# A change to a kernel

A Trainium2 kernel in raw Bass. Each change is traced through the code before it is run; then its result is given, and at the end why.

## The inputs

From the reference program:

~~~python
D_MODEL = 1024
BATCH = 1
SEQ = 512
DEPTH = 2
H_ATTN = 8
D_ATTN = 64
ATTN_QK = H_ATTN * 2 * D_ATTN
ATTN_V = H_ATTN * 2 * D_ATTN
Q_BLOCK = 128
N_BUCKETS = 32
MAX_DISTANCE = 128
H_MLSTM = 4
DK_MLSTM = 128
DV_MLSTM = 256
MLSTM_QK = H_MLSTM * DK_MLSTM
MLSTM_V = H_MLSTM * DV_MLSTM
N_MLSTM_GATES = 4
CONV_WIDTH = 3
MLSTM_CHUNK = 64
D_FF = ((8 * D_MODEL // 3 + 255) // 256) * 256
EPS = 1e-6
SPLIT_SIZES = (ATTN_QK, ATTN_QK, ATTN_V, MLSTM_QK, MLSTM_QK, MLSTM_V, MLSTM_V,
               N_MLSTM_GATES * H_MLSTM, D_MODEL, D_MODEL)
D_IN = 2 * ATTN_QK + ATTN_V + 2 * MLSTM_QK + 2 * MLSTM_V + N_MLSTM_GATES * H_MLSTM + 2 * D_MODEL
kernel_name = 'hybrid_diffattn_mlstm_encoder'
_drawn_inputs = setup_inputs
def setup_inputs(seed: int = 0) -> dict:
    key = jax.random.key(seed)
    ks = jax.random.split(key, 24)
    nrm = jax.random.normal
    D = D_MODEL
    def gain(k, n):
        return 1.0 + 0.05 * nrm(k, (DEPTH, n), jnp.float32)
    ib = 0.1 * nrm(ks[13], (DEPTH, 2, H_MLSTM), jnp.float32)
    fb = jnp.linspace(3.0, 6.0, H_MLSTM, dtype=jnp.float32) + 0.1 * nrm(ks[14], (DEPTH, 2, H_MLSTM), jnp.float32)
    return {
        'x': nrm(ks[0], (BATCH, SEQ, D), jnp.float32),
        'rel_bias': 0.5 * nrm(ks[1], (N_BUCKETS, H_ATTN), jnp.float32),
        'ln_mix_pre': gain(ks[2], D),
        'ln_mix_post': gain(ks[3], D),
        'ln_ffn_pre': gain(ks[4], D),
        'ln_ffn_post': gain(ks[5], D),
        'w_in': nrm(ks[6], (DEPTH, D, D_IN), jnp.float32) * D ** -0.5,
        'lambda_q1': 0.1 * nrm(ks[7], (DEPTH, D_ATTN), jnp.float32),
        'lambda_k1': 0.1 * nrm(ks[8], (DEPTH, D_ATTN), jnp.float32),
        'lambda_q2': 0.1 * nrm(ks[9], (DEPTH, D_ATTN), jnp.float32),
        'lambda_k2': 0.1 * nrm(ks[10], (DEPTH, D_ATTN), jnp.float32),
        'attn_subln': gain(ks[11], 2 * D_ATTN),
        'mlstm_conv': nrm(ks[12], (DEPTH, CONV_WIDTH, 2 * MLSTM_QK), jnp.float32) * CONV_WIDTH ** -0.5,
        'mlstm_gate_bias': jnp.concatenate([ib, fb], axis=1),
        'mlstm_norm': gain(ks[15], MLSTM_V),
        'w_branch_attn': nrm(ks[16], (DEPTH, ATTN_V, D), jnp.float32) * ATTN_V ** -0.5,
        'w_branch_mlstm': nrm(ks[17], (DEPTH, MLSTM_V, D), jnp.float32) * MLSTM_V ** -0.5,
        'w_out': nrm(ks[18], (DEPTH, D, D), jnp.float32) * D ** -0.5,
        'w_gate_up': nrm(ks[19], (DEPTH, D, 2 * D_FF), jnp.float32) * D ** -0.5,
        'w_down': nrm(ks[20], (DEPTH, D_FF, D), jnp.float32) * D_FF ** -0.5,
    }
def setup_inputs(seed=0):
    import zlib
    import numpy as np
    out = dict(_drawn_inputs(seed))
    spreads = {}
    factors = {'lambda_q2': 3.392}
    for name, (base, spread) in spreads.items():
        noise = np.random.default_rng([zlib.crc32(name.encode()), seed]).standard_normal(out[name].shape)
        drawn = base * np.exp(spread * noise) if base else spread * noise
        out[name] = __import__('jax').numpy.asarray(drawn.astype(out[name].dtype))
    for name, factor in factors.items():
        out[name] = (out[name] * factor).astype(out[name].dtype)
    return out
~~~

## The kernel

This version passes the check below. Parts that the changes do not touch are left out, as marked.

~~~python
import math
from contextlib import ExitStack, contextmanager
import concourse.bass as bass
from concourse import mybir
F32 = mybir.dt.float32
F32R = mybir.dt.float32r
ALU = mybir.AluOpType
ACT = mybir.ActivationFunctionType
P = 128
D = 1024
T = 512
KC = D // P
TB = T // P
HA = 8
DA = 64
HM = 4
DK = 128
DV = 256
DFF = 2816
FC = DFF // P
# ... lines 21 to 24 left out
U_GATE = 0
U_ATT = U_GATE + 2
U_MLSTM = U_ATT + 3 * HA
U_MERGE = U_MLSTM + 6 * HM
# ... lines 29 to 34 stand in the diff
C_MIX_PRE, C_MIX_POST, C_FFN_PRE, C_FFN_POST = 0, 8, 16, 24
C_HEAD = 32
C_SUBLN = C_HEAD + 8 * HM
C_BIAS_I, C_BIAS_F = C_SUBLN + 1, C_SUBLN + 2
C_LQ1, C_LQ2, C_LK1, C_LK2 = C_SUBLN + 3, C_SUBLN + 4, C_SUBLN + 5, C_SUBLN + 6
C_LAM_INIT, C_ONE_MINUS = C_SUBLN + 7, C_SUBLN + 8
SMALL = C_SUBLN + 9
TOEP = T + T - P
TOEP_SIZE = (P + 1) * 2 * T
class Count:
    def __init__(self):
        self.base, self.k = 0, 0
    def next(self, n=1):
        self.k += n
        return self.base + self.k
    def now(self):
        return self.base + self.k
@contextmanager
def loop(eng, n, per):
    with eng.Fori(0, n) as i:
        starts = {}
        for c, k in per.items():
            starts[c] = c.base, c.k
            c.base, c.k = c.now() + i * k, 0
        yield i
        assert all(c.k == k for c, k in per.items()), [(c.k, k) for c, k in per.items()]
    for c, k in per.items():
        c.base, c.k = starts[c][0], starts[c][1] + n * k
def hybrid_encoder(nc, depth, x_in, stream, small_in, rel_in, onehot_in, rows_dram, toep_dram, out):
    ctx = ExitStack()
    with ctx:
        sem = lambda name: ctx.enter_context(nc.semaphore(name))
        free = [nc.sbuf_base + (-nc.sbuf_base) % 64]
        def place(name, shape, dt, at=None):
# ... lines 69 to 79 left out
        ones = new("ones", [P, T])
# ... lines 81 to 86 left out
        small = new("small", [P, SMALL])
        lam = new("lam", [P, 8])
# ... lines 89 to 93 left out
        h_hi = new("h_hi", [P, KC, T], F32R)
        h_lo = new("h_lo", [P, KC, T], F32R)
        y, _ = place("y", [P, KC, T], F32, h_at)
        sq = [new(f"sq{i}", [P, T]) for i in range(2)]
        hf = [new(f"hf{i}", [P, T]) for i in range(3)]
        rinv = new("rinv", [P, T])
        acc = hf[2]
# ... lines 101 to 117 left out
        at = m_at
# ... lines 119 to 134 left out
        at = work_at
# ... lines 136 to 140 left out
        at = work_at
# ... lines 142 to 149 left out
        qm, at = place("qm", [P, T], F32, at)
        km, at = place("km", [P, T], F32, at)
        vm_t = []
        for i in range(2):
            t_, _ = place(f"vm_t{i}", [P, T], F32, masked_at + i * T * 4)
            vm_t.append(t_)
        vm, at = place("vm", [P, TB, DV + 1], F32, at)
# ... lines 157 to 160 left out
        hm, at = place("hm", [P, TB, DV], F32, at)
        hp, at = place("hp", [P, 8], F32, at)
        hg, at = place("hg", [P, 2, 2, TB], F32, at)
        sel, at = place("sel", [P, 2, P], F32, at)
        dn, at = place("dn", [P, 4, TB], F32, at)
        assert at <= nc.sbuf_usable_end, at
        free[0] = max(free[0], at)
        at = work_at
        g_hi, at = place("g_hi", [P, KC, T], F32R, at)
        g_lo, at = place("g_lo", [P, KC, T], F32R, at)
# ... lines 171 to 176 left out
        f_hi, at = place("f_hi", [P, FC, T], F32R, mix_at)
        f_lo, at = place("f_lo", [P, FC, T], F32R, at)
# ... lines 179 to 182 left out
        pf, at = place("pf", [P, T], F32, at)
        assert at <= nc.sbuf_usable_end, at
        onehot, at = place("onehot", [N_BUCKETS, 2 * T], F32, work_at)
        relt, at = place("relt", [N_BUCKETS, HA], F32, at)
        rows, _ = place("rows", [HA, 2 * T], F32, rows_at)
        pj = [ctx.enter_context(nc.psum_tensor(f"pj{i}", [P, T], F32)) for i in range(2)]
        sc = [ctx.enter_context(nc.psum_tensor(f"sc{i}", [P, T], F32)) for i in range(2)]
        tp = [ctx.enter_context(nc.psum_tensor(f"tp{i}", [P, T], F32)) for i in range(2)]
        oa = ctx.enter_context(nc.psum_tensor("oa", [P, T], F32))
        mi = ctx.enter_context(nc.psum_tensor("mi", [P, T], F32))
# ... lines 193 to 200 left out
        s_mi_free = sem("mi_free")
# ... lines 202 to 207 left out
        s_x = sem("x_chunk_ready")
# ... lines 209 to 215 left out
        s_dve = sem("dve_chain")
        s_pool = sem("pool_chain")
        s_lam_in = sem("lambda_products_ready")
        s_lam_sum = sem("lambda_sums_ready")
        s_lam_exp = sem("lambda_exps_ready")
# ... lines 221 to 236 left out
        s_at = sem("a_t_ready")
# ... lines 238 to 263 left out
        s_ff = sem("ffn_chunk_ready")
        s_y = sem("y_ready")
        s_sqy = sem("output_square_ready")
        s_sqacc = sem("output_square_added")
        s_acc = sem("output_squares_ready")
        s_accsum = sem("output_squares_summed")
# ... lines 270 to 274 left out
        def _(sp):
# ... lines 276 to 288 left out
        def _(pool):
# ... lines 290 to 292 left out
            pool.memset(ones[:], 1.0).then_inc(s_const, 1)
# ... lines 294 to 304 left out
            def split(i, s):
# ... lines 306 to 311 left out
                pool.tensor_tensor(w_hi[b][:], raw[s][:], zero[:].to_broadcast([P, D]), ALU.add).then_inc(s_hi, 1)
                pool.wait_ge(s_hi, n * RAW_SLOTS + (s + 1))
                pool.tensor_tensor(w_lo[b][:], raw[s][:], w_hi[b][:].bitcast(F32), ALU.subtract).then_inc(s_split, 1)
# ... lines 315 to 320 left out
        def _(pe):
            pj_use = [Count(), Count()]
            sc_use = [Count(), Count()]
            tp_use = [Count(), Count()]
            oa_use, mi_use = Count(), Count()
# ... lines 326 to 332 stand in the diff
            pe.wait_ge(s_in, 64)
            for i in range(2):
                pe.wait_ge(s_sc_free[i], sc_use[i].next())
                mm = pe.matmul(sc[i][0:HA, :], relt[:], onehot[:, i * T:(i + 1) * T], start=True, stop=True)
                mm.then_inc(s_rel, 1)
            def block_product(bank, b, k, hi, lo, kk, first, last):
                w = slice(k * P, (k + 1) * P)
                pe.matmul(pj[bank][:], w_hi[b][:, w], hi[:, kk, :], start=first, stop=False)
                pe.matmul(pj[bank][:], w_hi[b][:, w], lo[:, kk, :], start=False, stop=False)
                return pe.matmul(pj[bank][:], w_lo[b][:, w], hi[:, kk, :], start=False, stop=last)
            def product(l, u, uoff, bank, hi, lo, blocks, k0=0, first=True, last=True, at_chunk=None, chunk0=0):
                b = u % 2
                pe.wait_ge(s_split, l * UNITS + uoff + (u + 1))
                for k in range(blocks):
                    for work in (at_chunk or {}).get(chunk0 + k, ()):
                        work()
                    mm = block_product(bank, b, k, hi, lo, k0 + k, first and k == 0, last and k == blocks - 1)
                mm.then_inc(s_unit[b], 1)
            def tile(l, u, hi, lo, uoff=0, at_chunk=None, chunk0=0):
                pe.wait_ge(s_pj_free[u % 2], pj_use[u % 2].next())
                product(l, u, uoff, u % 2, hi, lo, KC, at_chunk=at_chunk, chunk0=chunk0)
            def tile_pair(l, u):
                for d in range(2):
                    pe.wait_ge(s_pj_free[d], pj_use[d].next())
                    pe.wait_ge(s_split, l * UNITS + (u + d + 1))
                for k in range(KC):
                    pe.wait_ge(s_h, hn.next())
                    for d in range(2):
                        mm = block_product(d, d, k, h_hi, h_lo, k, k == 0, k == KC - 1)
                        if k == KC - 1:
                            mm.then_inc(s_unit[d], 1)
            def sum_square(k):
                if k == 0:
                    pe.wait_ge(s_mi_free, mi_use.next())
                pe.wait_ge(s_sq, sqn.next())
                pe.matmul(mi[:], ones[:, 0:P], sq[k % 2][:], start=k == 0, stop=k == KC - 1).then_inc(s_squsd, 1)
# ... lines 369 to 375 stand in the diff
            tpi = [0]
            def transpose4(srcs, done):
                b = tpi[0] % 2
                tpi[0] += 1
                pe.wait_ge(s_tp_free[b], tp_use[b].next())
                for j, src in enumerate(srcs):
                    mm = pe.transpose(tp[b][:, j * P:(j + 1) * P], src, ident[:])
                mm.then_inc(done, 1)
            def taken(bank):
                pe.wait_ge(s_pj_free[bank], pj_use[bank].now() + 1)
            def v_transpose(h):
                taken(h % 2)
                transpose4([v_t[:, j * P:(j + 1) * P] for j in range(TB)], s_vtr)
            def scores(p, qb):
                for c in range(2):
                    pe.wait_ge(s_sc_free[c], sc_use[c].next())
                    q = q_hl[p][:, c, qb * P:(qb + 1) * P]
                    pe.matmul(sc[c][:], q, k_hh[p][:, c, :], start=True, stop=False)
                    pe.matmul(sc[c][:], q, k_l0[p][:, c, :], start=False, stop=True).then_inc(s_sc, 1)
            def a_transpose(kb):
                if kb == 0:
                    pe.wait_ge(s_a, an.next(TB))
                transpose4([s_tile[2 * qb][:, kb * P:(kb + 1) * P] for qb in range(TB)], s_atr)
            def values(p, kb):
                if kb == 0:
                    pe.wait_ge(s_vtok, vtokn.next())
                    pe.wait_ge(s_oa_free, oa_use.next())
                pe.wait_ge(s_at, atn.next())
                mm = pe.matmul(oa[:], v_tok[p][:, kb, :], a_t[kb][:], start=kb == 0, stop=kb == TB - 1)
                if kb == TB - 1:
                    mm.then_inc(s_pv, 1)
            def head_sum():
                pe.wait_ge(s_sqa, sqan.next())
                pe.wait_ge(s_mi_free, mi_use.next())
                pe.matmul(mi[:], ones[:, 0:P], sqa[:], start=True, stop=True).then_inc(s_ssa, 1)
            def step(l, h, hoff=0, before=True):
                p = h % 2
                at = {3: [lambda: v_transpose(h)]}
                for qb in range(TB):
                    at.setdefault(8 + 4 * qb, []).append(lambda qb=qb: scores(p, qb))
                if before:
                    for kb in range(TB):
                        at.setdefault(4 + kb, []).append(lambda kb=kb: a_transpose(kb))
                        at.setdefault(6 + kb, []).append(lambda kb=kb: values(1 - p, kb))
                    at[14] = [head_sum]
# ... lines 421 to 430 stand in the diff
                         oa_use: 2, mi_use: 2, hparn: 1, qmn: 1, vmtokn: 2, amn: 1, hnn: 1}
            per_layer = {pj_use[0]: 71, pj_use[1]: 71,
# ... lines 433 to 448 stand in the diff
                    pe.wait_ge(s_ready, cnt.next())
                    for j in range(TB):
                        mm = pe.transpose(sc[i][:, j * P:(j + 1) * P], src[:, j * P:(j + 1) * P], ident[:])
                    mm.then_inc(s_gtr, 1)
                step(l, 0, before=False)
                with loop(pe, HA // 2 - 1, per_pair) as i:
                    step(l, 1, i * 2)
                    step(l, 2, i * 2)
                step(l, HA - 1)
                for kb in range(TB):
                    a_transpose(kb)
# ... lines 460 to 468 stand in the diff
                        pe.matmul(bank[:], sel[:, d, :], neg_m[:], start=True, stop=True).then_inc(s_bc, 1)
                    for j in range(2, 4):
                        tile(l, U_MLSTM + j, h_hi, h_lo, h * 6)
                    for e in range(2):
                        pe.wait_ge(s_tp_free[e], tp_use[e].next())
                        taken(e)
                        for j in range(TB):
# ... lines 476 to 478 left out
                    for jb in range(TB):
# ... lines 480 to 482 left out
                    tile(l, U_MLSTM + 4, h_hi, h_lo, h * 6)
                    pe.wait_ge(s_am, amn.next())
                    pe.wait_ge(s_vmtok, vmtokn.next(2))
                    for tb in range(TB):
                        pair = [(oa, s_oa_free, oa_use), (mi, s_mi_free, mi_use)] if tb % 2 == 0 else \
                            [(tp[0], s_tp_free[0], tp_use[0]), (tp[1], s_tp_free[1], tp_use[1])]
                        for d, (bank, s_free, use) in enumerate(pair):
                            pe.wait_ge(s_free, use.next())
                            js = range(tb + 1) if d == 0 else range(tb, TB)
                            for jb in js:
                                mm = pe.matmul(bank[:, 0:DV + 1], d_tile[4 * d + jb][:, tb * P:(tb + 1) * P],
# ... lines 494 to 505 stand in the diff
                    tile(l, U_MERGE + 1, h_hi, h_lo, i * 4)
                    pe.wait_ge(s_mo, mon.now())
                    tile(l, U_MERGE + 2, a_hi, a_lo, i * 4)
                    tile(l, U_MERGE + 3, m_hi, m_lo, i * 4)
                pe.wait_ge(s_mg, mgn.next(8))
                for j in range(KC):
                    tile(l, U_OUT + j, g_hi, g_lo)
                sum_output()
                for k in range(KC):
                    sum_square(k)
                tile_pair(l, U_FFN)
# ... lines 517 to 528 stand in the diff
            chain = Count()
            def link(ins):
                ins.then_inc(s_act, 1)
                act.wait_ge(s_act, chain.next())
            squsd, xn, hfn, lamn, gfmn, vtrn, maxn, atrn, pvn, ssan, rfn = (Count() for _ in range(11))
            sqaccn, accsumn = Count(), Count()
            hparn, bcn, maskn, cvn, vmtrn, hmn, mon, mgn, ffn, yn = (Count() for _ in range(10))
# ... lines 536 to 540 left out
            for i in range(2):
                act.wait_ge(s_rel, i + 1)
                link(act.activation(rows[:, i * T:(i + 1) * T], sc[i][0:HA, :], ACT.Copy))
                act.sem_inc(s_sc_free[i], 1)
            act.sem_inc(s_rows, 1)
            def log_exp_table():
                act.preload_act_table_set("natural_log_exp_and_others")
            def square(src, k):
                if k >= 2:
                    act.wait_ge(s_squsd, squsd.now() + (k - 1))
                act.activation(sq[k % 2][:], src, ACT.Square).then_inc(s_sq, 1)
            def rinv_from_mi(width, ready):
                link(act.activation(rinv[:], mi[:], ACT.Ln, scale=1.0 / width, bias=eps[:]))
                act.sem_inc(s_mi_free, 1)
                act.activation(rinv[:], rinv[:], ACT.Exp, scale=-0.5).then_inc(ready, 1)
            def norm_before():
                for k in range(KC):
                    act.wait_ge(s_x, xn.next())
                    square(x[:, k, :], k)
                act.wait_ge(s_squsd, squsd.next(KC))
                rinv_from_mi(D, s_rinv)
                for k in range(KC):
                    act.wait_ge(s_hf, hfn.next())
                    act.activation(h_hi[:, k, :], hf[k % 3][:], ACT.Copy).then_inc(s_hhi, 1)
            def norm_after():
                log_exp_table()
                for j in range(KC):
                    act.wait_ge(s_y, yn.next())
# ... lines 569 to 575 stand in the diff
                act.wait_ge(s_unit[u % 2], unit(l, u, extra))
                ins = act.activation(dst, pj[u % 2][:], func, scale=scale, bias=bias_ap)
                if done is None:
                    ins.then_inc(s_pj_free[u % 2], 1)
                else:
                    link(ins)
                    act.sem_inc(s_pj_free[u % 2], 1)
                    act.sem_inc(done, 1)
# ... lines 584 to 587 left out
            def from_tp(dst, done, cnt, s_full):
# ... lines 589 to 592 left out
                act.sem_inc(s_tp_free[b], 1)
                act.sem_inc(done, 1)
            lanes = [slice(c * DA, (c + 1) * DA) for c in range(2)]
            def q_high(l, h, extra):
                u = U_ATT + 3 * h
                act.wait_ge(s_unit[u % 2], unit(l, u, extra))
                for c, r in enumerate(lanes):
                    last = act.activation(q_hl[h % 2][r, c, :], pj[u % 2][r, :], ACT.Copy, scale=DA ** -0.5)
                last.then_inc(s_qkhi, 1)
            def k_high(l, h, extra):
                u = U_ATT + 3 * h + 1
                act.wait_ge(s_unit[u % 2], unit(l, u, extra))
                for c, r in enumerate(lanes):
                    for dst in lanes:
                        last = act.activation(k_hh[h % 2][dst, c, :], pj[u % 2][r, :], ACT.Copy)
                last.then_inc(s_qkhi, 1)
            def v_out(l, h, extra):
                evac(l, U_ATT + 3 * h + 2, extra, v_t[:])
            def v_tokens(p):
# ... lines 612 to 632 stand in the diff
                act.wait_ge(s_toep, 16 * HA)
                load_bias(0, 0, 0)
                k_high(l, 0, 0)
                v_out(l, 0, 0)
                def step(h, pairs=0, before=True):
                    p = h % 2
                    def exp(t):
                        act.wait_ge(s_max, maxn.next())
                        act.activation(s_tile[t][:], s_tile[t][:], ACT.Exp, bias=stat[:, 1, t:t + 1],
                                       accum_out=stat[:, 2, t:t + 1]).then_inc(s_exp, 1)
                    if h < HA - 1:
# ... lines 644 to 680 left out
                with loop(act, HM, per_mlstm) as h:
                    for qk in (qm, km):
                        act.wait_ge(s_cv, cvn.next())
                        last = act.activation(qk[:], qk[:], ACT.Silu)
                    last.then_inc(s_qm, 1)
                    log_exp_table()
                    act.wait_ge(s_hpar, hparn.next())
                    for d in range(2):
                        act.wait_ge(s_bc, bcn.next())
                        act.wait_ge(s_mask, maskn.next())
                        for jb in range(TB):
# ... lines 692 to 697 left out
                            last = act.activation(tile_[:, me], masked[d][:, jb, :], ACT.Exp, bias=b)
                        link(last)
                        act.sem_inc(s_tp_free[d], 1)
                        act.sem_inc(s_dexp, 1)
                    evac(l, U_MLSTM + 2, h * 3, vm_t[0][:])
                    evac(l, U_MLSTM + 3, h * 3, vm_t[1][:])
                    for e in range(2):
# ... lines 705 to 707 left out
                        act.sem_inc(s_tp_free[e], 1)
                        act.sem_inc(s_vmtok, 1)
                    evac(l, U_MLSTM + 4, h * 3, sig_o[0][:], func=ACT.Sigmoid)
                    log_exp_table()
                    for tb in range(TB):
                        act.wait_ge(s_hm, hmn.next())
                        last = act.activation(sq[tb // 2][:, tb % 2 * DV:(tb % 2 + 1) * DV], hm[:, tb, :], ACT.Square, accum_out=dn[:, 2, tb:tb + 1])
                    link(last)
                    link(act.activation(dn[:, 2, :], dn[:, 2, :], ACT.Ln, scale=1.0 / DV, bias=eps[:]))
                    act.activation(dn[:, 3, :], dn[:, 2, :], ACT.Exp, scale=-0.5).then_inc(s_rm, 1)
                    evac(l, U_MLSTM + 5, h * 3, sig_o[1][:], s_so, ACT.Sigmoid)
                    act.wait_ge(s_mo, mon.next(2))
                with loop(act, KC, {mgn: 1}) as i:
                    for j, dst in enumerate((sga, sgm)):
                        act.wait_ge(s_unit[j], unit(l, U_MERGE + j, i * 2))
                        act.activation(dst[:], pj[j][:], ACT.Sigmoid).then_inc(s_sg, 1)
# ... lines 724 to 729 stand in the diff
                    act.wait_ge(s_ff, ffn.next())
                norm_after()
            act.wait_ge(s_x, xn.next(KC))
            act.dma_start(out.rearrange("(k p) t -> p k t", p=P), x[:]).then_inc(s_out, 16)
            act.wait_ge(s_out, 16)
        @block.vector
        def _(dve):
            chain = Count()
            def link(ins):
# ... lines 739 to 745 stand in the diff
            def at(t_, i):
                return t_[:, bass.ds(i, 1), :].rearrange("p a t -> p (a t)")
            def norm_before(g):
                dve.wait_ge(s_rinv, rinvn.next())
                def low(k):
                    dve.wait_ge(s_hhi, hhin.next())
                    dve.tensor_tensor(h_lo[:, k, :], hf[k % 3][:], h_hi[:, k, :].bitcast(F32),
                                      ALU.subtract).then_inc(s_h, 1)
                for k in range(KC):
                    if k >= 3:
                        dve.wait_ge(s_h, hn.next())
                    dve.scalar_tensor_tensor(out=hf[k % 3][:], in0=x[:, k, :], scalar=small[:, g + k:g + k + 1],
                                             in1=rinv[:], op0=ALU.mult, op1=ALU.mult).then_inc(s_hf, 1)
# ... lines 759 to 761 left out
                hn.next(3)
            def norm_after(l, last_units, g):
                for j, u in enumerate(last_units):
                    dve.wait_ge(s_unit[u % 2], unit(l, u))
# ... lines 766 to 790 stand in the diff
                                       1.0, None, ALU.mult))
                dve.tensor_tensor(lam[:, 0:2], small[:, C_LQ1:C_LQ1 + 2], small[:, C_LK1:C_LK1 + 2],
# ... lines 793 to 801 stand in the diff
                    dve.wait_ge(s_qkhi, qkhin.next())
                    for c, (r, dst) in enumerate(zip(lanes, lanes[::-1])):
                        last = dve.scalar_tensor_tensor(out=q_hl[h % 2][dst, c, :], in0=pj[h % 2][r, :], scalar=DA ** -0.5,
                                                        in1=q_hl[h % 2][r, c, :].bitcast(F32),
                                                        op0=ALU.mult, op1=ALU.subtract)
                    last.then_inc(s_pj_free[h % 2], 1)
                def k_low(h):
                    dve.wait_ge(s_qkhi, qkhin.next())
                    for c, r in enumerate(lanes):
                        last = dve.tensor_tensor(k_l0[h % 2][r, c, :], pj[1 - h % 2][r, :],
                                                 k_hh[h % 2][r, c, :].bitcast(F32), ALU.subtract)
                    last.then_inc(s_pj_free[1 - h % 2], 1)
                for k_l in k_l0:
                    for c, r in enumerate(lanes[::-1]):
                        dve.memset(k_l[r, c, :].bitcast(F32), 0.0)
                back = (slice(32, 64), slice(None, None, -1))
                dve.wait_ge(s_gif, gifn.next())
                dve.wait_ge(s_gln, gln.next())
                link(dve.scalar_tensor_tensor(out=log_f[:], in0=g_f[:], scalar=0.0, in1=g_abs[:],
                                              op0=ALU.min, op1=ALU.subtract))
                link(dve.tensor_tensor_scan(cum_f[:], ones[:], log_f[:], 0.0, ALU.mult, ALU.add))
                link(dve.tensor_tensor_scan(cum_f[back], ones[32:64, :], log_f[back], 0.0, ALU.mult, ALU.add))
                link(dve.tensor_tensor(g_rel[:], g_i[:], cum_f[:], ALU.subtract))
                q_low(0)
                link(dve.tensor_tensor_scan(m_run[:], g_rel[:], g_rel[:], 0.0, ALU.max, ALU.max))
# ... lines 827 to 832 stand in the diff
                    dve.tensor_copy(dst[:].rearrange("p b n -> p (b n)"), sc[i][:]).then_inc(s_sc_free[i], 1)
                def combine(qb):
                    p0, p1 = s_tile[2 * qb], s_tile[2 * qb + 1]
                    dve.wait_ge(s_exp, expn.next(2))
                    link(dve.reciprocal(stat[:, 3, 2 * qb:2 * qb + 2], stat[:, 2, 2 * qb:2 * qb + 2]))
                    link(dve.tensor_scalar(stat[:, 4, qb:qb + 1], stat[:, 3, 2 * qb + 1:2 * qb + 2], lam[:, 5:6],
                                           None, ALU.mult))
                    link(dve.tensor_scalar(p1[:], p1[:], stat[:, 4, qb:qb + 1], None, ALU.mult))
                    dve.scalar_tensor_tensor(out=p0[:], in0=p0[:], scalar=stat[:, 3, 2 * qb:2 * qb + 1],
                                             in1=p1[:], op0=ALU.mult, op1=ALU.add).then_inc(s_a, 1)
                def head_output(h):
                    dve.wait_ge(s_ra, ran.next())
                    dve.scalar_tensor_tensor(out=at(a_hi, h), in0=oa[:], scalar=lam[:, 6:7], in1=rinv[:],
                                             op0=ALU.mult, op1=ALU.mult)
                    link(dve.scalar_tensor_tensor(out=hf[0][:], in0=oa[:], scalar=lam[:, 6:7], in1=rinv[:],
                                                  op0=ALU.mult, op1=ALU.mult))
                    dve.sem_inc(s_oa_free, 1)
                    link(dve.tensor_tensor(at(a_lo, h), hf[0][:], at(a_hi, h).bitcast(F32), ALU.subtract))
                    dve.sem_inc(s_rinv_free, 1)
                def step(h, passed=0, before=True):
                    b = h % 2
                    dve.wait_ge(s_bias[b], biasn[b].next(16))
                    if before:
                        dve.wait_ge(s_atr, atrn.next(TB))
                    for t in range(8):
                        qb = t // 2
                        dve.wait_ge(s_sc, scn.next())
                        dve.memset(junk[:], 0.0)
                        link(dve.tensor_tensor_reduce(out=s_tile[t][:], in0=sc[t % 2][:],
                                                      in1=bias[b][:, T - P - qb * P:2 * T - P - qb * P],
                                                      scale=1.0, scalar=-3e38, op0=ALU.add, op1=ALU.max,
                                                      accum_out=stat[:, 0, t:t + 1]))
                        dve.sem_inc(s_sc_free[t % 2], 1)
                        dve.tensor_scalar(stat[:, 1, t:t + 1], stat[:, 0, t:t + 1], -1.0, None,
                                          ALU.mult).then_inc(s_max, 1)
                        if t % 2 == 1 and t >= 3:
                            combine(qb - 1)
                        if h < HA - 1 and t in (1, 5):
                            (q_low if t == 1 else k_low)(h + 1)
                    combine(TB - 1)
                    if before:
                        head_output(passed + (h - 1))
                step(0, before=False)
                with loop(dve, HA // 2 - 1, per_pair) as i:
                    step(1, i * 2)
                    step(2, i * 2)
                step(HA - 1)
                head_output(HA - 1)
                with loop(dve, HM, per_mlstm) as h:
                    dve.tensor_scalar(hp[:], small[:, bass.ds(h * 8 + C_HEAD, 8)], 1.0, None, ALU.mult)
                    for g, src in enumerate((gcol, ecol)):
                        for d in range(2):
                            dve.tensor_scalar(hg[:, g, d, :], src[:, :, bass.ds(h + 32 * d, 1)].rearrange("p b a -> p (b a)"),
                                              1.0, None, ALU.mult)
                    dve.memset(vm[:, :, DV:DV + 1], 1.0)
                    for d in range(2):
                        last = dve.tensor_scalar(sel[:, d, :], ident[:, bass.ds(h + 32 * d, 1)].to_broadcast([P, P]),
                                                 1.0, None, ALU.mult)
                    link(last)
                    dve.sem_inc(s_hpar, 1)
                    for j, cv in enumerate((qm, km)):
                        bank = pj[j]
                        dve.wait_ge(s_unit[j], unit(l, U_MLSTM + j, h * 3))
                        link(dve.tensor_scalar(cv[:], bank[:], hp[:, 3 * j + 1:3 * j + 2], None, ALU.mult))
# ... lines 897 to 901 left out
                        dve.sem_inc(s_pj_free[j], 1)
                        dve.sem_inc(s_cv, 1)
                    for d, mask in enumerate((mask_fw, mask_bw)):
                        dve.wait_ge(s_bc, bcn.next())
                        dve.tensor_tensor(masked[d][:], tp[d][:].rearrange("p (b n) -> p b n", b=TB),
                                          mask[:].unsqueeze(1).to_broadcast([P, TB, P]), ALU.add).then_inc(s_mask, 1)
                    dve.wait_ge(s_dexp, dexpn.next(2))
                    for jb in range(TB):
                        dve.wait_ge(s_st, stn.next())
                        for d in range(2):
                            r = slice(jb * P, T) if d == 0 else slice(0, (jb + 1) * P)
                            t_ = d_tile[4 * d + jb]
                            last = dve.scalar_tensor_tensor(out=t_[:, r], in0=sc[jb % 2][:, r], scalar=DK ** -0.5,
                                                            in1=t_[:, r], op0=ALU.mult, op1=ALU.mult)
                        if jb < TB - 1:
                            last.then_inc(s_sc_free[jb % 2], 1)
                    link(last)
                    dve.sem_inc(s_sc_free[1], 1)
                    dve.sem_inc(s_am, 1)
                    for tb in range(TB):
                        dve.wait_ge(s_num, numn.next(2))
                        f, b_ = (oa, mi) if tb % 2 == 0 else (tp[0], tp[1])
                        for d, bank in enumerate((f, b_)):
                            last = dve.tensor_scalar(dn[:, d, tb:tb + 1], bank[:, DV:DV + 1], -1.0,
                                                     hg[:, 1, d, tb:tb + 1], ALU.mult, ALU.max)
                        link(last)
                        for d, bank in enumerate((f, b_)):
                            last = dve.tensor_tensor(dn[:, d, tb:tb + 1], bank[:, DV:DV + 1],
# ... lines 930 to 935 left out
                        for s in ((s_oa_free, s_mi_free) if tb % 2 == 0 else s_tp_free):
                            dve.sem_inc(s, 1)
                        dve.sem_inc(s_hm, 1)
                    dve.wait_ge(s_rm, rmn.next())
                    for tb in range(TB):
                        last = dve.tensor_scalar(hm[:, tb, :], hm[:, tb, :], dn[:, 3, tb:tb + 1], None, ALU.mult)
                    last.then_inc(s_hn, 1)
                    dve.wait_ge(s_so, son.next())
                    for e in range(2):
# ... lines 945 to 948 left out
                        dve.sem_inc(s_sc_free[e], 1)
                        link(dve.tensor_scalar(at(m_hi, c), hf[e][:], 1.0, None, ALU.mult))
                        dve.tensor_tensor(at(m_lo, c), hf[e][:], at(m_hi, c).bitcast(F32), ALU.subtract).then_inc(s_mo, 1)
                with loop(dve, KC, {chain: 4, sgn: 2}) as i:
                    for j in range(2):
                        dve.wait_ge(s_sg, sgn.next())
                        dve.sem_inc(s_pj_free[j], 1)
                    dve.wait_ge(s_unit[0], unit(l, U_MERGE + 2, i * 2))
                    dve.tensor_tensor(mg_a[:], pj[0][:], sga[:], ALU.mult).then_inc(s_pj_free[0], 1)
                    dve.wait_ge(s_unit[1], unit(l, U_MERGE + 3, i * 2))
                    link(dve.tensor_tensor(mg_m[:], pj[1][:], sgm[:], ALU.mult))
                    dve.sem_inc(s_pj_free[1], 1)
# ... lines 961 to 963 left out
                    dve.sem_inc(s_mg, 1)
                norm_after(l, [U_OUT + j for j in range(KC)], C_MIX_POST)
                norm_before(C_FFN_PRE)
                with loop(dve, FC, {chain: 3, siln: 1}) as i:
                    dve.wait_ge(s_sil, siln.next())
                    dve.sem_inc(s_pj_free[0], 1)
                    dve.wait_ge(s_unit[1], unit(l, U_FFN + 1, i))
                    link(dve.tensor_tensor(pf[:], pj[1][:], sil[0][:], ALU.mult))
                    dve.sem_inc(s_pj_free[1], 1)
                    link(dve.tensor_scalar(at(f_hi, i), pf[:], 1.0, None, ALU.mult))
                    link(dve.tensor_tensor(at(f_lo, i), pf[:], at(f_hi, i).bitcast(F32), ALU.subtract))
                    dve.sem_inc(s_ff, 1)
                norm_after(l, [U_DOWN + 3 * j + 2 for j in range(KC)], C_FFN_POST)
def kernel(**inputs):
# ... lines 978 to 988 left out
    small = np.zeros((depth, P, SMALL), f4)
    n_qk = HA * 2 * DA
    for l in range(depth):
# ... lines 992 to 1004 left out
        m0 = 3 * HA
        for h in range(HM):
            order = [m0 + h, m0 + HM + h, m0 + 2 * HM + 2 * h, m0 + 2 * HM + 2 * h + 1,
                     m0 + 4 * HM + 2 * h, m0 + 4 * HM + 2 * h + 1]
            for j, n in enumerate(order):
                s[U_MLSTM + 6 * h + j] = wt[n]
        gates = tiles(w[:, cols + 4 * HM:])
        wa, wm = tiles(a["w_branch_attn"][l]), tiles(a["w_branch_mlstm"][l])
        for i in range(KC):
            for j, t in enumerate([gates[i], gates[KC + i], wa[i], wm[i]]):
                s[U_MERGE + 4 * i + j] = t
        s[U_OUT:U_OUT + KC] = tiles(a["w_out"][l])
        gu = tiles(a["w_gate_up"][l])
        for i in range(FC):
            s[U_FFN + 2 * i], s[U_FFN + 2 * i + 1] = gu[i], gu[FC + i]
# ... lines 1020 to 1026 stand in the diff
                         (C_FFN_POST, "ln_ffn_post")]:
            sm[:, c0:c0 + KC] = a[name][l].reshape(KC, P).T
        conv = a["mlstm_conv"][l].reshape(3, 2, HM, P)
        for h in range(HM):
            c0 = C_HEAD + 8 * h
            sm[:, c0:c0 + 3] = conv[:, 0, h].T
            sm[:, c0 + 3:c0 + 6] = conv[:, 1, h].T
            sm[:, c0 + 6:c0 + 8] = a["mlstm_norm"][l].reshape(HM, 2, P)[h].T
        sm[:, C_SUBLN] = a["attn_subln"][l]
        for c0, name in [(C_LQ1, "lambda_q1"), (C_LQ2, "lambda_q2"), (C_LK1, "lambda_k1"), (C_LK2, "lambda_k2")]:
            sm[:DA, c0] = a[name][l]
        lam_init = 0.8 - 0.6 * math.exp(-0.3 * l)
        sm[:, C_LAM_INIT] = lam_init
# ... lines 1040 to 1052 left out
    args = [nc.dram_tensor(k, v.shape, F32, kind="ExternalInput").ap() for k, v in arrays.items()]
# ... lines 1054 to 1059 left out
~~~

## The check

Each version is built for the chip and then run in the instruction-level simulator with its race detector on. The run must end, and the outputs must be finite and agree with the reference within bounds. A version can fail by a data race, a semaphore race, a deadlock, NaN or inf, wrong values, a read of memory that it has not written, or a refusal by the build. The simulator fills memory that was never written with NaN and refuses most reads of bytes that still belong to an earlier tile.

## Change 1, to the kernel above

~~~diff
--- before.py
+++ after.py
@@ -29,6 +29,7 @@
 U_OUT = U_MERGE + 4 * KC
 U_FFN = U_OUT + KC
 U_DOWN = U_FFN + 2 * FC
+DOWN_BLOCKS = [FC // 3 + (part < FC % 3) for part in range(3)]
 UNITS = U_DOWN + 3 * KC
 RAW_SLOTS = 4
 SPLIT_SLOTS = 2
@@ -326,7 +327,7 @@
             sqn, hn, vtokn, an, atn, sqan = (Count() for _ in range(6))
             lamn, greln, gemn = Count(), Count(), Count()
             hparn, qmn, vmtokn, amn, hnn = (Count() for _ in range(5))
-            mon, mgn, ffn, accn = Count(), Count(), Count(), Count()
+            mon, mgn, ffn, accn, sqyn = (Count() for _ in range(5))
             for s in [*s_pj_free, *s_sc_free, *s_tp_free, s_oa_free, s_mi_free]:
                 pe.sem_inc(s, 1)
             pe.wait_ge(s_const, 7)
@@ -369,7 +370,9 @@
             def sum_output():
                 pe.wait_ge(s_acc, accn.next())
                 pe.wait_ge(s_mi_free, mi_use.next())
-                pe.matmul(mi[:], ones[:, 0:P], acc[:], start=True, stop=True).then_inc(s_accsum, 1)
+                pe.matmul(mi[:], ones[:, 0:P], acc[:], start=True, stop=False)
+                pe.wait_ge(s_sqy, sqyn.next(KC))
+                pe.matmul(mi[:], ones[:, 0:P], sq[(KC - 1) % 2][:], start=False, stop=True).then_inc(s_accsum, 1)
             def proj(l, h, hoff=0, at_chunk=None):
                 for j in range(3):
                     tile(l, U_ATT + 3 * h + j, h_hi, h_lo, 3 * hoff, at_chunk, j * KC)
@@ -421,10 +424,11 @@
                 if h < HA - 1:
                     proj(l, h + 1, hoff, at)
                 else:
-                    taken((h + 1) % 2)
-                    for c in sorted(at):
-                        for work in at[c]:
-                            work()
+                    qb_at = {8 + 4 * qb: 6 + 3 * qb for qb in range(TB)} | {14: 13}
+                    at = {c: [w for c0, ws in at.items() if qb_at.get(c0, c0) == c for w in ws]
+                          for c in range(2 * KC)}
+                    for j in range(2):
+                        tile(l, U_MLSTM + j, h_hi, h_lo, 0, at, j * KC)
             per_pair = {pj_use[0]: 3, pj_use[1]: 3, sc_use[0]: 8, sc_use[1]: 8, tp_use[0]: 5, tp_use[1]: 5,
                         oa_use: 2, mi_use: 2, vtokn: 2, an: 8, atn: 8, sqan: 2}
             per_mlstm = {pj_use[0]: 3, pj_use[1]: 3, sc_use[0]: 3, sc_use[1]: 3, tp_use[0]: 4, tp_use[1]: 4,
@@ -433,16 +437,16 @@
                          sc_use[0]: 32 + 4 * 3 + 1, sc_use[1]: 32 + 4 * 3 + 1,
                          tp_use[0]: 20 + 4 * 4, tp_use[1]: 20 + 4 * 4,
                          oa_use: 8 + 4 * 2, mi_use: 4 + 1 + 8 + 4 * 2,
-                         sqn: 16, accn: 2, hn: 16, vtokn: 8, an: 32, atn: 32, sqan: 8, lamn: 1,
+                         sqn: 16, accn: 2, sqyn: 16, hn: 16, vtokn: 8, an: 32, atn: 32, sqan: 8, lamn: 1,
                          greln: 1, gemn: 1, hparn: 4, qmn: 4, vmtokn: 8, amn: 4, hnn: 4,
                          mon: 8, mgn: 8, ffn: FC}
             with loop(pe, depth, per_layer) as l:
+                for k in range(KC):
+                    sum_square(k)
+                tile_pair(l, U_GATE)
                 pe.wait_ge(s_lam_in, lamn.next())
                 pe.wait_ge(s_mi_free, mi_use.next())
                 pe.matmul(mi[:, 0:2], ones[:, 0:P], lam[:, 0:2], start=True, stop=True).then_inc(s_lam_sum, 1)
-                for k in range(KC):
-                    sum_square(k)
-                tile_pair(l, U_GATE)
                 proj(l, 0)
                 for i, (src, s_ready, cnt) in enumerate([(g_rel, s_grel, greln), (g_abs, s_gem, gemn)]):
                     pe.wait_ge(s_sc_free[i], sc_use[i].next())
@@ -460,9 +464,7 @@
                 for kb in range(TB):
                     values(1, kb)
                 head_sum()
-                with loop(pe, HM, per_mlstm) as h:
-                    for j in range(2):
-                        tile(l, U_MLSTM + j, h_hi, h_lo, h * 6)
+                def mlstm(h, more):
                     pe.wait_ge(s_hpar, hparn.next())
                     for d, bank in enumerate(tp):
                         pe.wait_ge(s_tp_free[d], tp_use[d].next())
@@ -494,12 +496,19 @@
                                                vm[:, jb, :], start=jb == js[0], stop=jb == js[-1])
                             mm.then_inc(s_num, 1)
                     tile(l, U_MLSTM + 5, h_hi, h_lo, h * 6)
+                    if more:
+                        tile(l, U_MLSTM + 6, h_hi, h_lo, h * 6)
                     pe.wait_ge(s_hn, hnn.next())
                     for e in range(2):
                         pe.wait_ge(s_sc_free[e], sc_use[e].next())
                         for tb in range(TB):
                             mm = pe.transpose(sc[e][:, tb * P:(tb + 1) * P], hm[:, tb, e * P:(e + 1) * P], ident[:])
                         mm.then_inc(s_htr, 1)
+                    if more:
+                        tile(l, U_MLSTM + 7, h_hi, h_lo, h * 6)
+                with loop(pe, HM - 1, per_mlstm) as h:
+                    mlstm(h, True)
+                mlstm(HM - 1, False)
                 mon.next(2 * HM)
                 with loop(pe, KC, {pj_use[0]: 2, pj_use[1]: 2}) as i:
                     tile(l, U_MERGE, h_hi, h_lo, i * 4)
@@ -517,12 +526,13 @@
                 with loop(pe, FC - 1, {pj_use[0]: 1, pj_use[1]: 1}) as i:
                     tile(l, U_FFN + 2, h_hi, h_lo, i * 2)
                     tile(l, U_FFN + 3, h_hi, h_lo, i * 2)
-                pe.wait_ge(s_ff, ffn.next(FC))
+                pe.wait_ge(s_ff, ffn.next(FC - 1))
                 for j in range(KC):
                     pe.wait_ge(s_pj_free[j % 2], pj_use[j % 2].next())
-                    for part, blocks in enumerate((8, 8, FC - 16)):
-                        product(l, U_DOWN + 3 * j + part, 0, j % 2, f_hi, f_lo, blocks, 8 * part,
-                                part == 0, part == 2)
+                    for part, blocks in enumerate(DOWN_BLOCKS):
+                        k0 = sum(DOWN_BLOCKS[:part])
+                        product(l, U_DOWN + 3 * j + part, 0, j % 2, f_hi, f_lo, blocks, k0, part == 0, part == 2,
+                                {FC - 1: [lambda: pe.wait_ge(s_ff, ffn.next())]} if j == 0 else None, k0)
                 sum_output()
         @block.scalar
         def _(act):
@@ -569,7 +579,7 @@
                     if j >= 2:
                         act.wait_ge(s_sqacc, sqaccn.now() + (j - 1))
                     act.activation(sq[j % 2][:], y[:, j, :], ACT.Square).then_inc(s_sqy, 1)
-                sqaccn.next(KC)
+                sqaccn.next(KC - 2)
                 act.wait_ge(s_accsum, accsumn.next())
                 rinv_from_mi(D, s_rinv)
             def evac(l, u, extra, dst, done=None, func=ACT.Copy, scale=1.0, bias_ap=0.0):
@@ -612,21 +622,21 @@
                 from_tp(v_tok[p][:].rearrange("p b n -> p (b n)"), s_vtok, vtrn, s_vtr)
             per_pair = {chain: 2 * (1 + 4 + 1), maxn: 16, vtrn: 2, atrn: 8, pvn: 2, ssan: 2, rfn: 2}
             per_mlstm = {chain: 7, hparn: 1, bcn: 2, maskn: 2, cvn: 2, vmtrn: 2, hmn: TB, mon: 2}
-            per_layer = {chain: 84, squsd: 16, sqaccn: 16, accsumn: 2, xn: 16, hfn: 16, lamn: 1,
+            per_layer = {chain: 84, squsd: 16, sqaccn: 12, accsumn: 2, xn: 16, hfn: 16, lamn: 1,
                          gfmn: 1, vtrn: 8, maxn: 64, atrn: 32, pvn: 8, ssan: 8, rfn: 9, hparn: 4, bcn: 8, maskn: 8,
                          cvn: 8, vmtrn: 8, hmn: 4 * TB, mon: 8, mgn: 8, ffn: FC, yn: 16}
             with loop(act, depth, per_layer) as l:
                 log_exp_table()
-                act.wait_ge(s_lam_sum, lamn.next())
-                link(act.activation(lam[:, 2:4], mi[:, 0:2], ACT.Exp))
-                act.sem_inc(s_mi_free, 1)
-                act.sem_inc(s_lam_exp, 1)
                 norm_before()
                 evac(l, U_GATE, 0, g_i[:], func=ACT.Identity, bias_ap=small[:, C_BIAS_I:C_BIAS_I + 1])
                 evac(l, U_GATE + 1, 0, g_f[:], s_gif, ACT.Identity, bias_ap=small[:, C_BIAS_F:C_BIAS_F + 1])
                 link(act.activation(g_abs[:], g_f[:], ACT.Abs))
                 link(act.activation(g_abs[:], g_abs[:], ACT.Exp, scale=-1.0))
                 act.activation(g_abs[:], g_abs[:], ACT.Ln, bias=one[:]).then_inc(s_gln, 1)
+                act.wait_ge(s_lam_sum, lamn.next())
+                link(act.activation(lam[:, 2:4], mi[:, 0:2], ACT.Exp))
+                act.sem_inc(s_mi_free, 1)
+                act.sem_inc(s_lam_exp, 1)
                 q_high(l, 0, 0)
                 act.wait_ge(s_gfm, gfmn.next())
                 act.activation(g_abs[:], g_fm[:], ACT.Exp, scale=-1.0).then_inc(s_gem, 1)
@@ -724,6 +734,7 @@
                     act.wait_ge(s_mg, mgn.next())
                 norm_after()
                 norm_before()
+                act.preload_act_table(ACT.Silu)
                 with loop(act, FC, {ffn: 1}) as i:
                     act.wait_ge(s_unit[0], unit(l, U_FFN, i))
                     act.activation(sil[0][:], pj[0][:], ACT.Silu).then_inc(s_sil, 1)
@@ -739,7 +750,7 @@
                 ins.then_inc(s_dve, 1)
                 dve.wait_ge(s_dve, chain.next())
             rinvn, hhin, gln, gtr, scn, expn, ran, lamn, gifn = (Count() for _ in range(9))
-            hn, sqyn, atrn, qkhin = Count(), Count(), Count(), Count()
+            hn, sqyn, atrn, qkhin, xn = (Count() for _ in range(5))
             lanes = [slice(c * DA, (c + 1) * DA) for c in range(2)]
             biasn = [Count(), Count()]
             bcn, dexpn, stn, numn, rmn, htrn, son, sgn, siln = (Count() for _ in range(9))
@@ -766,25 +777,38 @@
                     link(dve.tensor_scalar(y[:, j, :], pj[j % 2][:], 1.0, None, ALU.mult))
                     dve.sem_inc(s_pj_free[j % 2], 1)
                     dve.sem_inc(s_y, 1)
+                    if j == KC - 1:
+                        sqyn.next()
+                        break
                     dve.wait_ge(s_sqy, sqyn.next())
                     if j == 0:
                         link(dve.tensor_scalar(acc[:], sq[0][:], 1.0, None, ALU.mult))
                     else:
                         link(dve.tensor_tensor(acc[:], acc[:], sq[j % 2][:], ALU.add))
-                    dve.sem_inc(s_sqacc, 1)
-                dve.sem_inc(s_acc, 1)
+                    dve.sem_inc(s_sqacc if j < KC - 2 else s_acc, 1)
                 dve.wait_ge(s_rinv, rinvn.next())
+                first = chain.now()
+                def add(k):
+                    dve.wait_ge(s_dve, first + (k + 1))
+                    dve.tensor_tensor(x[:, k, :], x[:, k, :], hf[k % 2][:], ALU.add).then_inc(s_x, 1)
                 for k in range(KC):
-                    link(dve.scalar_tensor_tensor(out=hf[k % 2][:], in0=y[:, k, :], scalar=small[:, g + k:g + k + 1],
-                                                  in1=rinv[:], op0=ALU.mult, op1=ALU.mult))
-                    dve.tensor_tensor(x[:, k, :], x[:, k, :], hf[k % 2][:], ALU.add).then_inc(s_x, 1)
+                    if k >= 2:
+                        dve.wait_ge(s_x, xn.now() + (k - 1))
+                    dve.scalar_tensor_tensor(out=hf[k % 2][:], in0=y[:, k, :], scalar=small[:, g + k:g + k + 1],
+                                             in1=rinv[:], op0=ALU.mult, op1=ALU.mult).then_inc(s_dve, 1)
+                    if k >= 1:
+                        add(k - 1)
+                add(KC - 1)
+                chain.next(KC)
+                xn.next(KC)
             per_pair = {chain: 2 * (8 + 3 * 4 + 2), scn: 16, expn: 16, ran: 2, atrn: 8, qkhin: 4, biasn[0]: 16, biasn[1]: 16}
             per_mlstm = {chain: 1 + 3 * 2 + 1 + 5 * 4 + 2 * 2, bcn: 2, dexpn: 2, stn: 4, numn: 8, rmn: 1, htrn: 2, son: 1}
-            per_layer = {chain: 459, rinvn: 4, hhin: 16, gln: 1, gtr: 2, scn: 64, expn: 64, ran: 8, lamn: 1, gifn: 1,
+            per_layer = {chain: 457, rinvn: 4, hhin: 16, gln: 1, gtr: 2, scn: 64, expn: 64, ran: 8, lamn: 1, gifn: 1,
                          biasn[0]: 64, biasn[1]: 64, bcn: 8, dexpn: 8, stn: 16, numn: 32, rmn: 4, htrn: 8,
-                         son: 4, sgn: 16, siln: FC, hn: 16, sqyn: 16, atrn: 28, qkhin: 16}
+                         son: 4, sgn: 16, siln: FC, hn: 16, sqyn: 16, atrn: 28, qkhin: 16, xn: 16}
             dve.wait_ge(s_const, 7)
             dve.wait_ge(s_in, 64)
+            xn.next(KC)
             dve.sem_inc(s_x, KC)
             with loop(dve, depth, per_layer) as l:
                 link(dve.tensor_scalar(small[:], small_all[:, bass.ds(l, 1), :].rearrange("p a c -> p (a c)"),
@@ -793,9 +817,6 @@
                                   ALU.mult).then_inc(s_lam_in, 1)
                 dve.tensor_tensor(lam[:, 6:7], small[:, C_SUBLN:C_SUBLN + 1], small[:, C_ONE_MINUS:C_ONE_MINUS + 1],
                                   ALU.mult)
-                dve.wait_ge(s_lam_exp, lamn.next())
-                link(dve.tensor_tensor(lam[:, 4:5], lam[:, 3:4], lam[:, 2:3], ALU.subtract))
-                link(dve.tensor_tensor(lam[:, 5:6], lam[:, 4:5], small[:, C_LAM_INIT:C_LAM_INIT + 1], ALU.subtract))
                 norm_before(C_MIX_PRE)
                 dve.sem_inc(s_rinv_free, 1)
                 def q_low(h):
@@ -827,6 +848,9 @@
                 link(dve.tensor_tensor_scan(m_run[back], g_rel[back], g_rel[back], 0.0, ALU.max, ALU.max))
                 dve.tensor_tensor(g_fm[:], cum_f[:], m_run[:], ALU.add).then_inc(s_gfm, 1)
                 dve.tensor_scalar(neg_m[:], m_run[:], -1.0, None, ALU.mult).then_inc(s_grel, 1)
+                dve.wait_ge(s_lam_exp, lamn.next())
+                link(dve.tensor_tensor(lam[:, 4:5], lam[:, 3:4], lam[:, 2:3], ALU.subtract))
+                link(dve.tensor_tensor(lam[:, 5:6], lam[:, 4:5], small[:, C_LAM_INIT:C_LAM_INIT + 1], ALU.subtract))
                 k_low(0)
                 for i, dst in enumerate((gcol, ecol)):
                     dve.wait_ge(s_gtr, gtr.next())
@@ -1020,7 +1044,8 @@
         dn = tiles(a["w_down"][l])
         for j in range(KC):
             for part in range(3):
-                c = dn[j][:, part * D:(part + 1) * D]
+                k0 = sum(DOWN_BLOCKS[:part]) * P
+                c = dn[j][:, k0:k0 + DOWN_BLOCKS[part] * P]
                 s[U_DOWN + 3 * j + part][:, :c.shape[1]] = c
         sm = small[l]
         for c0, name in [(C_MIX_PRE, "ln_mix_pre"), (C_MIX_POST, "ln_mix_post"), (C_FFN_PRE, "ln_ffn_pre"),
~~~

### Trace

1. Hunks in order.
   - `DOWN_BLOCKS`: FC = 22, so [8, 7, 7]. It replaces 8, 8, 6.
   - PE counters: `sqyn` added.
   - `sum_output`: two matmuls into `mi`, from `acc` and `sq[1]`, with a wait on `s_sqy` between them.
   - PE `step` for the last head: the units `U_MLSTM` and `U_MLSTM+1` are run with the `at` work spread over chunks 0..15.
   - `per_layer`: `sqyn: 16`. Lambda matmul moved after `tile_pair(l, U_GATE)`.
   - `mlstm(h, more)`: the first two units of the next head are hoisted into the previous head's body; the loop covers HM-1 heads and the last is peeled.
   - FFN: `s_ff` wait split into FC-1 and one inside the first down product.
   - ACT: `sqaccn` 6 per norm, lambda Exp moved, Silu preload.
   - DVE: `norm_after` skips the last accumulation, pipelines the x update, `chain` 459 to 457, `xn` added; lambda chain moved.
   - Host: `w_down` slices follow `DOWN_BLOCKS`.

2. Down weights. Host part starts are 0, 8·128, 15·128 with widths 1024, 896, 896, inside the D-wide slot. PE uses `k0 = sum(DOWN_BLOCKS[:part])`, 0, 8, 15, with `w = slice(k * P, ...)` local to the part and `k0 + k` for the activations. 15+7 = 22 = FC. The tail of a slot is not read by PE, since `range(blocks)` stops at 7. The layouts agree.

3. Split `s_ff` wait. `ffn.next(FC - 1)` covers 21; chunk 21 is reached at part 2, `chunk0 = 15`, k = 6, and the lambda runs `ffn.next()` before `block_product`. For j = 0 only: 21 + 1 = FC, matching `ffn: FC`. Parts 0 and 1 have chunks 0..7 and 8..14, so 21 is met once. Could banks deadlock? Down j = 0 needs pj[0] free; DVE releases pj[0] for FFN i = 21 after `s_sil`, before the last `s_ff`. No cycle. Earlier chunks 0..20 are guarded by the value 21, and DVE increments `s_ff` after linked writes of `f_hi` and `f_lo`. Does the weight supply stall? Units go in order, and `s_unit` increments are still one per product. Closed.

4. `norm_after` squares. ACT j: waits `s_y`, for j ≥ 2 waits `s_sqacc` at now + (j-1), writes `sq[j%2]`, increments `s_sqy`. j = 7 needs now + 6. DVE increments `s_sqacc` for j = 0..5, six times, and `s_acc` at j = 6. So ACT j = 7 waits for DVE's j = 5 add, which read sq[1]; j = 6 waits for 5, the j = 4 add on sq[0]. `sqaccn.next(KC - 2)` = 6, twice per layer 12. At the next norm_after the first waits are `now + 1`. Fine.
   DVE at j = 7 copies y, increments, calls `sqyn.next()` and breaks; sqyn total 8 per call, 16 per layer. Both PE and DVE wait `s_sqy` from ACT; multiple waiters are harmless.

5. PE side. `s_acc` follows the linked add of j = 6, so `acc` holds squares 0..6. `sqyn.next(KC)` waits for all 8, so sq[1] holds square 7. Accumulation: start=True, stop=False, then start=False, stop=True into the whole `mi` bank. Between them only a wait sits on PE, so no other matmul clears the bits. Who next writes sq[1]? ACT's `square` in `norm_before` with k = 1 has no wait, but ACT waited `s_accsum` before `rinv_from_mi`, and that increment sits on the second matmul. `acc` = hf[2] is next written by DVE in `norm_before`, after `s_rinv`, which follows ACT's accsum wait. hf[0], hf[1] likewise.
   Does `acc` need F32 agreement? `ones` and `sq` are F32, as before. Closed.

6. DVE pipelined update. `first = chain.now()`. k = 0: STT into hf[0], s_dve reaches first+1. k = 1: STT into hf[1]; then `add(0)` waits first+1 and adds. k = 2: `s_x ≥ xn.now() + 1` means add 0 done, so hf[0] may be overwritten; then add(1) waits first+2. k = 7: waits now + 6, adds 0..5 done; hf[1] was read by add(5). Then add(6), add(7) waits first+8. `chain.next(KC)` gives 8, as the eight links gave before.
   Is s_dve shared by two increments in flight? STT 0 and STT 1 may both be pending at the wait for first+1. If a later one could complete first, the wait could be met by a different increment. Both are DVE instructions in one queue; the Trainium skill calls the VectorE queue strict FIFO, and `norm_before` in the same kernel has `s_h` increments counted the same way by DVE's own waits (`s_h` with k ≥ 3 while several subtracts are outstanding). Same-engine increments in order are met in order. First-value waits then name a definite instruction. Closed.
   hf WAR at k = 0: hf[0] was last read before; hf[2]=acc is untouched here.

7. `xn` count. Initially `xn.next(KC)` = 8 beside `dve.sem_inc(s_x, KC)`. Per layer two norm_afters give 16. At layer 0's first norm_after, now = 8, s_x = 8. k = 2 waits 9, the first add. Consistent. Cross-engine: ACT's `xn` is also 16 per layer. ACT's final `s_x` wait of KC more reaches 8 + 16·2 = 40. Good.
   After `norm_after`, does `norm_before` on DVE read x safely? It waits `s_rinv`, which ACT raises after waiting all s_x and squares. At the last norm_after of layer 0 the next layer begins with `small` rewritten: `small` was read by the STTs as scalars; the last STT is covered by add(7)'s wait on first+8. Good; linked.

8. Chain totals. Removed links: per norm_after the j = 7 add, one each, 2 per layer: 459 - 2 = 457. The lambda links moved, not removed. Correct.

9. Lambda move. PE order: sum_square over `mi`, gate pair, then the lambda matmul on `mi[:, 0:2]` with `s_mi_free`. ACT: norm_before frees mi in `rinv_from_mi`, gate evacuations, Ln, then waits `s_lam_sum`, Exp, frees `mi`. PE takes `mi_use` in the order squares, lambda; ACT frees in the same order. DVE waits `s_lam_exp` after `neg_m`, before `k_low(0)`. Cycle? Before that DVE's `q_low(0)` waits `s_qkhi` from ACT's `q_high`, which now follows the lambda Exp; that needs only PE's lambda matmul, which needs `s_lam_in` (raised early) and the free of mi. PE then does `proj(l, 0)`, whose first unit bank is U_ATT = 2, pj[0], freed by the gate evac. No cycle. ACT's `s_gfm` wait follows `q_high`, and DVE gives it before the lambda wait. Readers: `lam[:, 5:6]` first in `combine`, later on DVE and linked. `lam[:, 2:4]` in the next layer: ACT's Exp overwrites after DVE's read long before. `lam[:, 0:2]` rewritten by DVE at the next layer: PE's read finished before. `lam[:, 6:7]` unlinked: its readers come much later with links between.
   PE's fp32 read of a 2-column moving operand is unchanged.

10. Last-head step. `at` originally: 3: v_transpose; scores at 8, 12, 16, 20; a_transpose 4..7; values 6..9; head_sum 14. The map gives 8→6, 12→9, 16→12, 20→15, 14→13. Does the filter spoil other keys? Key 8 also holds values(kb=2): `at.setdefault(8 + 4 * qb, []).append(scores)` comes first, then `6 + kb` with kb = 2 appends values(2) to key 8. So values(2) moves to chunk 6 along with scores(0).
   Order at chunk 6: the dict is walked in insertion order: 3, 8, 12, 16, 20, 4, 5, 6, 7, 9, 14. So key 8's list [scores(0), values(2)] comes before key 6's list [a_transpose(2), values(0)].

11. What does that do? Insertion of `values` at key 6 after a_transpose(2): key 6 = [a_transpose(2), values(0)]; key 7 = [a_transpose(3), values(1)]; key 9 = [values(3)]. The new chunk 6 list is scores(0), values(2), a_transpose(2), values(0); chunk 7: a_transpose(3), values(1); chunk 9: scores(1), values(3).
   So values(2) is issued before values(0). In `values`, kb == 0 does the `s_vtok` and `s_oa_free` waits and start=True. values(2) runs `pe.wait_ge(s_at, atn.next())`, taking the first of the four counts, then `pe.matmul(oa[:], v_tok[p][:, 2, :], a_t[2][:], start=kb == 0 (False), ...)`.

12. Is `a_t[2]` ready? It is filled by ACT from a_transpose(2), which PE issues after this matmul. The wait is met by a_transpose(0)'s evacuation, so `a_t[2]` still holds the previous head's block 2. No deadlock: a_transposes 0 and 1 were issued at chunks 4 and 5. Then values(0) with start=True clears the bits and overwrites `oa`, discarding the values(2) product; the Trainium skill says on PSUM that `first_mm` clears the whole bank over the written quadrants and overwrites. So block 2's contribution for head HA-2 is lost in the sum of 0, 1, 3.
   Is the call reached? `before` is True by default and `step(l, HA - 1)` takes the else branch, on each layer.

13. Race possibilities come earlier. values(2) writes `oa` without the `s_oa_free` wait: DVE's `head_output` of the preceding head reads `oa`. In the DVE order, that head_output is last in its step 6, and `s_oa_free` would be raised after both reads. PE got past a_transpose(0), which waited `s_a` for TB combines of head 6 (`an.next(TB)`), and all of head 6's combines precede `head_output(5)` on DVE. After combine's increment DVE runs head_output(5), reading `oa`. PE's chain to values(2): a_transpose(0) after combine(3), then ACT's copy raises `s_at`. ACT's own order between evacuation and rinv is left out. Nothing printed makes values(2) wait for DVE's `oa` reads; both are on one bank.
   Also ACT writes a_t[2] for head 6 after `s_atr` for a_transpose(2), which PE issues after values(2); the increment there is on a later PE instruction, so this read/write is ordered by PE queue order. The `v_tok[p]` read precedes the `s_vtok` wait: ACT's v_tokens write to that buffer and PE's read lack their wait, unless the ACT copies happened before `s_at`.

14. Can head_output(5) in fact be ordered? `s_ra` for head 5 comes from ACT after `s_ssa`, i.e. PE's head_sum of step 6, itself before. If ACT's evacuation for a_transpose(0) only needs `s_atr`, DVE's reads are unordered with values(2). scores(0) just ahead waits `s_sc_free`, raised by DVE in head 6's t = 6, 7, before head_output(5), so it does not help. A race detector would see the `oa` conflict first, before any comparison of values.

15. Remaining. mLSTM hoist: `tile(l, U_MLSTM + 6, ..., h * 6)` is the next head's unit 0; parity order 4, 5, 6, then 7 after the transposes. DVE frees pj[0] and pj[1] through `s_cv` work, in the following iteration, after its current tail; the tail needs `s_htr`, issued before unit 7, and unit 6 needs pj[0] freed by ACT's unit 4 evac. No cycle. pj counts stay 3 each per body; the total of 71 balances, since two hoisted units move from the loop to the last step. The old `taken((h + 1) % 2)` is gone, but for h = 7 v_transpose at chunk 3 still runs `taken(1)` with pj[1] not yet used by unit 1. Silu preload is a table load only.

16. Weighing. The certain fault is the reordering of values(2) before values(0) in the last step, which drops one key block of head 6 in both layers. Ahead of it stands the unguarded write to `oa` while DVE may still read it for head 5: the `s_oa_free` wait sits in values(0), later on PE. The detector would report that during layer 0, before any output comparison. Lines of ACT's step are left out, so an ordering through them cannot be wholly excluded; then the reordering would be what fails. The forecast is a data race, with wrong values second.

Verdict before the run: it fails with a data race (chance of passing: 4 in 100).

### Result

The version failed with a data race.

~~~text
PsumBankConflict: PSUM bank conflict (core 0): PE WRITE(oa) and the earlier DVE READ(oa) both use PSUM bank 6, partitions 0-31, and nothing orders them: the earlier instruction is DVE instruction #420 and engine PE is only synchronized with DVE instructions through #418.
Prior Instruction I-4550 : DVE TensorScalarPtr out=[dt.float32@hf0_73_set:[[512, 128], [1, 512]]] in=[dt.float32@oa_set:[[512, 128], [1, 512]], dt.float32@lam_58_set+6:[[8, 128], [1, 1]], dt.float32@rinv_76_set:[[512, 128], [1, 512]]] op0=AluOpType.mult reverse0=False op1=AluOpType.mult reverse1=False apply_transpose=False is_tensor_scalar_addr=False is_scalar_tensor_tensor=True is_tensor_tensor_scan=False negate_second_output=False  update:S[dve_chain]++1
Current Instruction I-1134 :  PE Matmult wait:S[a_t_ready]>=R[PE_tmp_1131] out=[dt.float32@oa_set:[[512, 128], [1, 512]]] in=[dt.float32@a_t2_104_set:[[512, 128], [1, 512]], dt.float32@v_tok0_100_set+256:[[512, 128], [1, 128]]] start_tensor_calc=False stop_tensor_calc=False tile_size=(128, 128) tile_position=(0, 0) 
~~~

## Trying a fix

Step 13 found it: I-1134, the `values(2)` matmul on `a_t[2]`, writes `oa` ahead of the `s_oa_free` wait in `values(0)`; DVE #420 is `head_output`'s second read, and PE is synchronized only through #418. The remap must move scores alone.

~~~diff
--- before.py
+++ after.py
@@ -416,16 +416,13 @@
                 at = {3: [lambda: v_transpose(h)]}
                 for qb in range(TB):
-                    at.setdefault(8 + 4 * qb, []).append(lambda qb=qb: scores(p, qb))
+                    at.setdefault(8 + 4 * qb if h < HA - 1 else 6 + 3 * qb, []).append(lambda qb=qb: scores(p, qb))
                 if before:
                     for kb in range(TB):
                         at.setdefault(4 + kb, []).append(lambda kb=kb: a_transpose(kb))
                         at.setdefault(6 + kb, []).append(lambda kb=kb: values(1 - p, kb))
-                    at[14] = [head_sum]
+                    at[14 if h < HA - 1 else 13] = [head_sum]
                 if h < HA - 1:
                     proj(l, h + 1, hoff, at)
                 else:
-                    qb_at = {8 + 4 * qb: 6 + 3 * qb for qb in range(TB)} | {14: 13}
-                    at = {c: [w for c0, ws in at.items() if qb_at.get(c0, c0) == c for w in ws]
-                          for c in range(2 * KC)}
                     for j in range(2):
                         tile(l, U_MLSTM + j, h_hi, h_lo, 0, at, j * KC)
~~~

The last step keeps scores at 6, 9, 12, 15 and `head_sum` at 13, while values stay at 6 to 9 in order, so the `s_vtok` and `s_oa_free` waits come first and each `s_at` count names its own block. Scores(1) precedes values(3), but needs only DVE's first two tiles, so no cycle appears. Counts are unchanged. The remaining risk is a fault elsewhere in the large change, hidden until now, perhaps in left-out ACT lines. Chance of passing: 84 in 100.

The patched version failed with a data race.

~~~text
RaceCondition: Single-core race (core 0)
WRITE(s0_84) without proper synchronization with prior op READ(s0_84) which is PE instruction #5214, but this WRITE is only synchronized with PE instructions through #5210.
Prior Instruction I-1144 :  PE Matmult wait:S[tp_free0]>=R[PE_tmp_1141] out=[dt.float32@tp0_set:[[512, 128], [1, 128]]] in=[dt.float32@ident_49_set:[[128, 128], [1, 128]], dt.float32@s0_84_set+256:[[512, 128], [1, 128]]] start_tensor_calc=True stop_tensor_calc=True is_transpose=True tile_size=(128, 128) tile_position=(0, 0) 
[cut]
~~~

### A second try, on top of the first

The first fault is gone; the `oa` conflict no longer shows. The message, cut before the writer, has PE #5214 (I-1144) reading `s0_84` at +256: the first transpose of `a_transpose(2)`. DVE's reduce into `s_tile[0]` is the likely writer, synchronized only through #5210. PE raises `s_atr` 7·4 + 4 = 32 times a layer, and ACT counts 32, but DVE's `atrn` counts only 28. In layer 1 DVE's wait for head 7 asks for 28 + 28 = 56, while head 6's transposes bring 60. Before the change `s_sc` covered them, since scores(0) at chunk 8 followed all transposes; moved to chunk 6, it precedes kb 2 and 3. DVE must count the last head's four too. This keeps the chunk spread, and the same count serves every head.

~~~diff
--- before.py
+++ after.py
@@ -803,5 +803,5 @@
             per_layer = {chain: 457, rinvn: 4, hhin: 16, gln: 1, gtr: 2, scn: 64, expn: 64, ran: 8, lamn: 1, gifn: 1,
                          biasn[0]: 64, biasn[1]: 64, bcn: 8, dexpn: 8, stn: 16, numn: 32, rmn: 4, htrn: 8,
-                         son: 4, sgn: 16, siln: FC, hn: 16, sqyn: 16, atrn: 28, qkhin: 16, xn: 16}
+                         son: 4, sgn: 16, siln: FC, hn: 16, sqyn: 16, atrn: 32, qkhin: 16, xn: 16}
             dve.wait_ge(s_const, 7)
             dve.wait_ge(s_in, 64)
@@ -900,4 +900,5 @@
                 step(HA - 1)
                 head_output(HA - 1)
+                atrn.next(TB)
                 with loop(dve, HM, per_mlstm) as h:
                     dve.tensor_scalar(hp[:], small[:, bass.ds(h * 8 + C_HEAD, 8)], 1.0, None, ALU.mult)
~~~

DVE's layer 1 wait for head 7 becomes 32 + 28 = 60, so all of head 6's transposes precede the write. The loop total is 24 + 4 + 4 = 32, as declared. Layer 0's waits are unchanged, and layer 1 now waits for the same events, so no new cycle should appear. Later parts, the hoisted mLSTM units and the last norm of layer 1, may still hide a race. Chance of passing: 83 in 100.

The patched version passed the check.

The run confirms both patches together; the count was never run without the slot fix, and the patched version was not run on a chip. It cures both faults: `values` keep their slots behind the waits, and each `s_atr` wait on DVE now asks for the transposes of the previous head in its own layer. The second message is cut before the writer, so that DVE's reduce is the writer is inferred. It fits the numbers: PE #5210 is the matmul of scores(0) that first raises `s_sc`, four instructions before #5214. Nothing of the change is given up. The first try's "The remap must move scores alone" is false: its own patch also moves `head_sum`, to 13.

## Why change 1 failed

The rule is in the message and in the Trainium skill's PSUM page: engines on one bank and quadrant must be ordered, and where two such accesses collide on the chip the hardware raises an error and the read can return wrong data. Before the change, values(0) at chunk 6 carried the waits for values(2) at chunk 8. The remap moved the whole list under key 8, values(2) included, to chunk 6, ahead of values(0). Even without overlap, values(0) with start=True discards block 2.

The second fault has the rule of the semaphore count: a wait for at least a count orders only the increments that the count needs. When each layer raises a semaphore more often than the waiter counts, an increment left from the layer before can satisfy the wait. The short `atrn` was already in the kernel before the change. It was harmless there because PE issued scores(0) after the four transposes, so the wait on `s_sc` ordered them too. Moving scores(0) to chunk 6 took that cover away.

The trace in hindsight. The forecast was right, by the right cause for the first fault. Steps 12 and 13 decided it.

Step 10's "3, 8, 12, 16, 20, 4, 5, 6, 7, 9, 14" is false: kb = 0 inserts keys 4 and 6 and kb = 1 inserts 5 and 7, giving 4, 6, 5, 7, 9. Its "[a_transpose(2), values(0)]", repeated in step 11, is reversed: values(0) is appended at kb = 0, a_transpose(2) at kb = 2. Step 11's key 7, "[a_transpose(3), values(1)]", is likewise values(1) first. In chunk 6, values(2) still comes before values(0), right after scores(0).

Steps 13 and 14 rested on left-out ACT lines; the result settles that they do not order DVE's `oa` reads before values(2). The patched version no longer loses block 2. The trace did not compare DVE's `atrn: 28` with the 32 increments of a layer, so it missed the race that the first one hid.

To carry over. When scheduled work is moved by remapping its slot keys, list everything stored under each key and the resulting order within each slot, and check that the item carrying the buffer's wait and start flag still comes first. Check too that in each turn of a loop a waiter's count advances by as much as the semaphore is raised there. Where it advances by less, something else has to give the order, and a move can take that away.
